# A change to a kernel

A Trainium2 kernel in raw Bass. Each change is traced through the code before it is run; then its result is given, and at the end why.

## The inputs

From the reference program:

~~~python
D_MODEL = 1024
BATCH = 1
SEQ = 512
DEPTH = 1
HEAD_DIM = 64
D_MIX = D_MODEL
A_HEADS = D_MIX // 2 // HEAD_DIM
A_KV = A_HEADS // 4
B_HEADS = D_MIX // 2 // HEAD_DIM
B_KV = B_HEADS // 4
D_A = A_HEADS * HEAD_DIM
D_B = B_HEADS * HEAD_DIM
KV_A = A_KV * HEAD_DIM
KV_B = B_KV * HEAD_DIM
N_HEADS_TOTAL = A_HEADS + B_HEADS
SWA_WINDOW = 128
ATTN_BLOCK = 128
CMP_LEN = 32
CMP_STRIDE = 16
CMP_HIDDEN = 256
SEL_LEN = 64
SEL_TOPK = 16
NSA_WINDOW = 512
NSA_Q_CHUNK = 32
N_NSA_BRANCHES = 3
N_BUCKETS = 32
MAX_DISTANCE = 128
FORCE_BONUS = 1e4
EPS = 1e-6
PROJ_SIZES = (D_A, KV_A, KV_A, D_A,
              D_B, KV_B, KV_B, KV_B, KV_B, KV_B, KV_B, D_B, B_HEADS * N_NSA_BRANCHES)
D_PROJ = sum(PROJ_SIZES)
CONV_WIDTH = D_MODEL
CONV_K = 3
RET_HEADS = 4
RET_QK_DIM = D_MODEL // RET_HEADS
RET_V_DIM = 2 * RET_QK_DIM
RET_QK = RET_HEADS * RET_QK_DIM
RET_V = RET_HEADS * RET_V_DIM
CHUNK = 128
ROPE_BASE = 10000.0
D_FF = -(-8 * D_MODEL // (3 * 256)) * 256
def setup_inputs(seed=0):
    out = dict(first_inputs(seed))
    for name, value in second_inputs(seed + 1).items():
        if name != "x":
            out[name + "_2"] = value
    return out
def setup_inputs(seed=0):
    import zlib
    import numpy as np
    out = dict(_drawn_inputs(seed))
    spreads = {}
    factors = {'b_ada': 8.0,
     'norm_gain': 3.95,
     'b_nsa_gate': 8.0,
     'q_gain_a': 8.0,
     'k_gain_a': 8.0,
     'sinks': 32.564,
     'q_gain_b': 8.0,
     'k_gain_cmp': 8.0,
     'k_gain_sel': 8.0,
     'k_gain_win': 8.0,
     'cmp_pos_k': 8.0,
     'w_cmp_k1': 3.727,
     'w_cmp_k2': 3.877,
     'rel_bias': 2.795,
     'g_ret_2': 14.527,
     'g_ffn_2': 5.334}
    for name, (base, spread) in spreads.items():
        noise = np.random.default_rng([zlib.crc32(name.encode()), seed]).standard_normal(out[name].shape)
        drawn = base * np.exp(spread * noise) if base else spread * noise
        out[name] = __import__('jax').numpy.asarray(drawn.astype(out[name].dtype))
    for name, factor in factors.items():
        out[name] = (out[name] * factor).astype(out[name].dtype)
    return out
~~~

## The kernel

This version passes the check below. Parts that the changes do not touch are left out, as marked.

~~~python
from contextlib import ExitStack
import numpy as np
import concourse.bass as bass
from concourse import mybir
F32 = mybir.dt.float32
F32R = mybir.dt.float32r
ACT = mybir.ActivationFunctionType
ALU = mybir.AluOpType
AX = mybir.AxisListType.X
P = 128
S = 512
NI = S // P
D = 1024
KT = D // P
SLOTS = 4
AHEAD = 2
HD = 64
EPS = 1e-6
BIG = 1e30
LINE = 384
NC_PAD = 32
# ... lines 22 to 24 left out
D_FF = 2816
FT = D_FF // P
KC, VC, KA, VA, KS, VS, KW, VW, QA, QB, ZA, ZB = 0, 1, 2, 3, 4, 5, 6, 7, 8, 12, 16, 20
IN_COLS = [1792, 1920, 512, 640, 2048, 2176, 2304, 2432]
Q_COLS = [0, 1280]
Z_COLS = [768, 2560]
GB_COL = 3072
GA_COL, GR_COL = 9216, 10240
# ... lines 33 to 42 stand in the diff
NORM_GROUPS = [(0, 4), (4, 8), (8, 11)]
BCAST_AT = {19: (0, 1, 2), 20: (3, 4, 5), 21: (6, 7, 8), 22: (9, 10)}
NORM_O = [O_WO, O_O, O_DOWN]
RS_BANK = [4, 5, 6, 4]
# ... lines 47 to 53 left out
        self.i, self.branch = divmod(self.group, 3)
# ... lines 55 to 57 left out
        self.width = P * blocks
        self.first_block = self.i + 1 - blocks
# ... lines 60 to 64 left out
class Own:
    def __init__(self, eng, sem):
        self.eng, self.sem, self.base, self.n, self.it, self.per = eng, sem, 0, 0, None, 0
# ... lines 68 to 71 left out
    def wait(self):
        v = self.base + self.n
        self.eng.wait_ge(self.sem, v if self.it is None else self.it * self.per + v)
    def begin(self, it, per, first=0):
        self.base += self.n
        self.n, self.it, self.per = 0, it, per
# ... lines 78 to 82 left out
        self.n, self.it = 0, None
def at(it, per, base):
    return base if it is None else it * per + base
def hybrid_block(nc, x, c, w_ada, b_ada, norm_gain, w_in, b_nsa_gate, q_gain_a, k_gain_a, sinks,
# ... lines 87 to 92 left out
    with ExitStack() as stack:
        KB = 1024
        BASE = 16512
        def sb(name, shape, kb, dt=F32):
            return nc.alloc_sbuf_tensor_at(name, shape, dt, offset=BASE + int(kb * KB))
# ... lines 98 to 103 left out
        def const(name, shape, dt=F32):
            t = sb(name, shape, c_at[0] / KB, dt)
            c_at[0] += (int(np.prod(shape[1:])) * 4 + 31) // 32 * 32
            return t
# ... lines 108 to 117 left out
        gains = const("gains", [P, 6])
        line_far = const("bias_far", [P, 8])
        nsink = const("sinks_negated", [P, 8])
        gate_bias = const("gate_bias", [P, 24])
        gates = const("branch_gates", [P, NI, 24])
        sumsq = const("sum_squares", [P, NI])
        msq = const("mean_squares", [P, NI])
        rstd = const("rstd", [P, NI])
# ... lines 126 to 131 stand in the diff
        cmask = const("compressed_mask", [P, NI, NC_PAD])
        cmin = const("compressed_min", [P, 2, 16])
        cden = const("compressed_sum", [P, 2, 16])
        ccoef = const("compressed_coefficient", [P, NI, 8])
        w2k = sb("w_cmp_k2_twice", [P, 2, 2, HD], 56)
        w2v = sb("w_cmp_v2", [P, 2, HD], 57)
        vbd = const("v_compressed_diagonal", [P, 2, 4 * HD])
# ... lines 139 to 149 left out
        R = 60
        x_t = sb("x_t", [P, KT, S], R + 131)
        x_tok = sb("x_tok", [P, NI, D], R)
        t_h = sb("t_h", [P, KT, S], R)
        ada = sb("w_ada_shift_scale", [P, KT, 2048], R + 16)
# ... lines 155 to 161 stand in the diff
        sqx = sb("sqx", [P, D], R + 83)
        onehot = sb("onehot", [33, 2, LINE], R + 87)
        band_a = sb("band_a", [P, 8, 256], R)
        band_b = sb("band_b", [P, 8, S], R + 8)
        w1 = sb("w_cmp1", [P, CMP_T, 256], R + 24)
        shifted = sb("shifted", [P, 2, S], R + 40)
        xp = sb("cmp_in", [P, CMP_T, 2, NC_PAD], R + 44)
# ... lines 169 to 177 stand in the diff
        pt = sb("probs_t", [P, 2, S], R + 28)
        ob = sb("out_b", [P, NI, S], R + 32)
        oa = sb("out_a", [P, S], R + 40)
        o_tmp = sb("out_tmp", [P, S], R + 42)
        y_f = sb("y_f", [P, 2, NI, P], R + 44)
        y_hi = sb("y_hi", [P, KT, S], R + 48, F32R)
        y_lo = sb("y_lo", [P, KT, S], R + 64, F32R)
# ... lines 185 to 231 left out
        act_lo = sb("act_lo", [P, FT, S], R + 44, F32R)
        y_out = sb("y_out", [P, KT, S], R + 99)
        out_tok = sb("out_tok", [P, NI, D], R)
        ps = nc.alloc_psum_tensor("ps", [P, 8, S], F32)
        raw_in = [sem(f"raw_in{s}") for s in range(SLOTS)]
        raw_in2 = [sem(f"raw_in2_{s}") for s in range(SLOTS)]
        hi_done, lo_done = sem("hi_done"), sem("lo_done")
# ... lines 239 to 247 stand in the diff
                 "spill_done lgexp_done delta_done af_done ah_done al_done "
                 "lgt_done strip_done rot_done qkh_done qkl_done vtr_mm vh_done vl_done rs_mm pm_done ph_done pl_done rpv_mm "
                 "hsum_done mu_mm sub_done hsq_done hssq_done rst_mm rms2_done rrs_done rbc_mm val_done rh_done rl_done "
                 "back_in pool_own2 ob_done decay_done hpair_done ret_ev far_done mg_done mh_done ml_done prod_done fh_done fl_done fin_mm fin_a fin_d out_done").split()
# ... lines 252 to 261 stand in the diff
            if first and o >= 4:
# ... lines 263 to 273 stand in the diff
            mm.then_inc(unit_done, 1)
        def act_convert(act, it, per, u, kts=KT):
            slot = u % SLOTS
            act.wait_ge(raw_in[slot], at(it, 4 * per, 16 * (u // SLOTS + 1)))
            if u < U_PAIRED:
                act.wait_ge(raw_in2[slot], at(it, 4 * per, 16 * (u // SLOTS + 1)))
            if u >= SLOTS:
                act.wait_ge(unit_done, at(it, per, u - 3))
            act.activation(whi[:, slot, 0:kts], raw[:, slot, 0:kts], ACT.Copy).then_inc(hi_done, 1)
        def dve_convert(dve, it, per, u, kts=KT):
            slot = u % SLOTS
            dve.wait_ge(hi_done, at(it, per, u + 1))
            nc.vector.tensor_tensor(wlo[:, slot, 0:kts], raw[:, slot, 0:kts], whi[:, slot, 0:kts].bitcast(F32),
                                    ALU.subtract).then_inc(lo_done, 1)
        def act_out(act, it, per, u, dst, o, func, scale=1.0):
            count = at(it, per, u + 1)
            apart(act, it)
            act.wait_ge(unit_done, count)
            act.activation(dst, ps[:, o % 4], func, scale=scale).then_inc(evac, 1)
# ... lines 293 to 301 left out
        w_in_v = w_in[0].rearrange("(k p) n -> p k n", p=P)
# ... lines 303 to 313 left out
        def _(sp):
            def rows(dst, first, src):
                sp.dma_start(dst[first:first + src.shape[0], :], src).then_inc(m["vec_in"], 16)
# ... lines 317 to 330 left out
            sp.dma_start(x_tok[:], x[0].rearrange("(i p) d -> p i d", p=P)).then_inc(m["x_in"], 16)
            for k in range(KT):
                sp.dma_start(ada[:, k], w_ada_v[:, k, 0:2048]).then_inc(ada_in[k // 2], 16)
            def load(it, per, u, src, kts=KT):
                slot = u % SLOTS
                if u >= SLOTS:
                    converted = at(it, per, u - 3)
                    apart(sp, it)
                    sp.wait_ge(hi_done, converted)
                    sp.wait_ge(lo_done, converted)
                sp.dma_start(raw[:, slot, 0:kts], src).then_inc(raw_in[slot], 16)
            def load_pair(u, dst, dst2, src, src2):
                if u >= SLOTS:
                    sp.wait_ge(hi_done, u - 3)
                    sp.wait_ge(lo_done, u - 3)
                sp.dma_start(dst, src).then_inc(raw_in[u % SLOTS], 16)
                sp.dma_start(dst2, src2).then_inc(raw_in2[u % SLOTS], 16)
            def load_halves(u, cut):
                r, w = raw[:, u % SLOTS], w_in_v[:, :, cut:cut + P]
# ... lines 350 to 356 stand in the diff
                load_halves(u, IN_COLS[u])
            for u in range(8, 16):
                a = Q_COLS[(u - 8) // 4] + (u % 4) * HD
                r = raw[:, u % SLOTS]
                load_pair(u, r[:, :, 0:HD], r[:, :, HD:P], w_in_v[:, :, a:a + HD],
                          w_in_v[:, :, a + 4 * HD:a + 5 * HD])
            for u in range(16, 24):
                a = Z_COLS[(u - 16) // 4] + (u % 4) * P
                if u < U_PAIRED:
# ... lines 366 to 371 stand in the diff
                for k in range(4):
                    load(it, 4, U_WO + k, w_out_v[:, :, wide(it * 512 + k * P)])
            with sp.Fori(0, 2) as it:
                for t in range(4):
                    for n, off in enumerate((0, 2048, 1024)):
                        load(it, 12, U_CONV + 3 * t + n, w_in2_v[:, :, wide(it * 512 + off + t * P)])
            with sp.Fori(0, 4) as it:
# ... lines 379 to 396 left out
            with sp.Fori(0, 2) as it:
                for k in range(8):
                    half = k % 2
# ... lines 400 to 407 left out
            with sp.Fori(0, 2) as it:
                for k in range(12):
                    t, part = divmod(k, 3)
                    kts = KT if part < 2 else FT - 2 * KT
                    load(it, 12, U_DOWN + k, w_d_v[:, 8 * part:8 * part + kts, wide(it * 512 + t * P)], kts)
            for i in range(NI):
                sp.wait_ge(m["fin_a"], i + 1)
                sp.wait_ge(m["fin_d"], i + 1)
                sp.dma_start(out[0].rearrange("(i p) d -> p i d", p=P)[:, i], out_tok[:, i]).then_inc(m["out_done"], 16)
            sp.wait_ge(m["out_done"], 16 * NI)
        @block.gpsimd
        def _(pool):
# ... lines 420 to 437 left out
            own(g.affine_select(out=half_sel[:, 0:1], in_=half_sel[:, 0:1], compare_op=ALU.is_ge, fill=0.0,
                                base=HD - 1, pattern=[[0, 1]], channel_multiplier=-1))
            own(g.affine_select(out=half_sel[:, 1:2], in_=half_sel[:, 1:2], compare_op=ALU.is_ge, fill=0.0,
                                base=-HD, pattern=[[0, 1]], channel_multiplier=1))
# ... lines 442 to 446 left out
            g.memset(ones1[:], 1.0).then_inc(m["consts"], 1)
# ... lines 448 to 451 left out
            pool.wait_ge(m["line_ev"], 16)
            pool.dma_start(line_dram, line[:]).then_inc(m["line_out"], 16)
            pool.wait_ge(m["line_out"], 16)
# ... lines 455 to 457 left out
            pool.dma_start(band_b[:, :, 256:512],
                           bass.AP(line_dram.tensor, 8 * LINE + 127, skew)).then_inc(m["band_in"], 16)
            for n, (w, t) in enumerate(((w_cmp_k1, KC), (w_cmp_v1, VC))):
# ... lines 461 to 463 left out
                pool.wait_ge(evac, t + 1)
                if n:
                    pool.wait_ge(m["xp_done"], 1)
                for half in range(2):
                    for l in range(2):
                        pool.dma_start(shifted[HD * l:HD * l + HD, half, 0:S - l],
                                       proj[HD * half:HD * half + HD, t, l:S]).then_inc(m["sh_in"], 16)
                if n == 0:
                    hrs = 0
                    for a, b in NORM_GROUPS:
                        hrs += 1
                        if hrs == 2:
                            pool.wait_ge(m["kms_done"], 1)
                            rsqrt(kc_rs[0:NC_PAD, :], kc_ms[0:NC_PAD, :], 2, NC_PAD).then_inc(m["krs_done"], 1)
                        pool.wait_ge(m["hms_done"], hrs)
                        rsqrt(rstd_h[:, 8 * a:8 * b], msq_h[:, 8 * a:8 * b], 8 * (b - a)).then_inc(m["hrs_done"], 1)
            def norm_rs(q):
                pool.wait_ge(nrm["ms_done"], q + 1)
                rsqrt(rstd[:], msq[:], NI).then_inc(nrm["rs_done"], 1)
            norm_rs(0)
            pool.dma_start(cos_t[:], rope_cos).then_inc(m["tab_in"], 16)
            pool.dma_start(sin_t[:], rope_sin).then_inc(m["tab_in"], 16)
            pool.wait_ge(nrm["t_done"], KT)
            pool.dma_start(x1_dram, x_t[:]).then_inc(m["spill_done"], 16)
            pool.wait_ge(m["al_done"], 8)
# ... lines 489 to 513 left out
            pool.wait_ge(m["rl_done"], 16)
# ... lines 515 to 518 left out
        def _(act):
            a = nc.scalar
            act.wait_ge(m["x_in"], 16)
            for i in range(NI):
                if i:
                    act.wait_ge(m["sumsq_done"], i)
                a.activation(sqx[:], x_tok[:, i], ACT.Square, accum_out=sumsq[:, i:i + 1]).then_inc(m["sumsq_done"], 1)
            act.wait_ge(m["col_done"], 1)
            a.activation(csilu[:], col[:, V_C:V_C + 8], ACT.Silu).then_inc(m["csilu_done"], 1)
            for k in range(KT):
                act.wait_ge(m["x_tr"], k + 1)
                a.activation(x_t[:, k], ps[:, k % 4], ACT.Copy).then_inc(m["x_ev"], 1)
            for h in range(16):
                act.wait_ge(m["line_mm"], h + 1)
# ... lines 533 to 543 stand in the diff
                a.activation(h_hi[:, k], t_h[:, k], ACT.Identity, bias=mod[:, k:k + 1]).then_inc(m["hh_done"], 1)
            for n in range(4):
                act_convert(act, None, 0, n + AHEAD)
                act_out(act, None, 0, n, proj[:, n], n, ACT.Copy)
# ... lines 548 to 552 left out
            def square(t):
                if t >= 4:
                    act.wait_ge(m["st_mm"], t - 3)
                else:
                    act.wait_ge(evac, NORM_TILES[t] + 1)
                a.activation(proj[:, 20 + t % 4], proj[:, NORM_TILES[t]], ACT.Square).then_inc(m["sq_done"], 1)
            for n in range(16, 24):
                act_convert(act, None, 0, n + AHEAD)
                if n == 20:
                    act.wait_ge(m["st_mm"], 11)
# ... lines 563 to 569 left out
                if n == 17:
                    act.wait_ge(m["c2_mm"], 1)
                    for g in range(2):
                        half = slice(g * HD, (g + 1) * HD)
                        a.activation(kcmp[half, :], ps[half, 7, 128 + 32 * g:160 + 32 * g], ACT.Copy).then_inc(m["kc_ev"], 1)
                    act.wait_ge(m["kc_ev"], 2)
                    a.activation(kc_sq[:], kcmp[:], ACT.Square).then_inc(m["kcsq_done"], 1)
                if n == 21:
                    act.wait_ge(m["c1_mm"], 2)
                    for t in range(2):
# ... lines 580 to 585 stand in the diff
            act.wait_ge(m["gb_add"], 1)
            a.activation(gates[:], gates[:], ACT.Sigmoid).then_inc(m["gb_done"], 1)
            act.wait_ge(m["csub_done"], 1)
            a.activation(sc[:], sc[:], ACT.Exp, scale=-1.0).then_inc(m["cexp_done"], 1)
            act.wait_ge(m["ctr_mm"], 1)
            a.activation(pt[:, 0], ps[:, 2], ACT.Copy).then_inc(m["cpt_a"], 1)
            for s in range(STEPS):
# ... lines 593 to 602 left out
                if 0 <= t < N_ATT and t % 2 == 1:
# ... lines 604 to 607 left out
                    a.activation(pt[:, 1, 0:w], ps[:, 3, 0:w], ACT.Copy).then_inc(m["pt_a"], 1)
# ... lines 609 to 613 left out
                if i is not None:
                    for half in range(2):
                        act.wait_ge(m["yf_done"], 2 * i + half + 1)
                        a.activation(y_hi[:, 4 * half:4 * half + 4, i * P:(i + 1) * P], y_f[:, half],
                                     ACT.Copy).then_inc(m["yh_done"], 1)
            def out_and_square(it, per, u, per_o, o, q, t, scale):
# ... lines 620 to 622 left out
                act.wait_ge(nrm["x_done"], count)
                a.activation(t[:, 2 + o % 2], tile_of(x_t, it, per_o, o - NORM_O[q]), ACT.Square).then_inc(nrm["xsq_done"], 1)
            def round_norm(q, dst, t):
                for k in range(KT):
                    act.wait_ge(nrm["t_done"], q * KT + k + 1)
                    a.activation(dst[:, k], t[:, k], ACT.Copy).then_inc(nrm["h_done"], 1)
# ... lines 629 to 635 left out
            with act.Fori(0, 2) as it:
                for t in range(4):
# ... lines 638 to 643 left out
                    a.activation(tile_of(a_hi, it, 4, t), tt[:, t % 2], ACT.Copy).then_inc(m["ah_done"], 1)
# ... lines 645 to 651 left out
            with act.Fori(0, RET_HEADS) as it:
                def p_round(j):
                    act.wait_ge(m["pm_done"], at(it, 4, j + 1))
                    a.activation(p_hi[:, j], p_f[:, j % 2], ACT.Copy).then_inc(m["ph_done"], 1)
                def v_round(t):
                    act.wait_ge(m["vtr_mm"], at(it, 4, t + 1))
                    a.activation(v_hi[:, :, t * P:(t + 1) * P],
                                 ps[:, 4 + t].rearrange("p (j e) -> p j e", j=NI), ACT.Copy).then_inc(m["vh_done"], 1)
                for k in range(8):
# ... lines 661 to 666 left out
                    if k in (3, 5):
                        dst = q_hi if k == 3 else k_hi
                        act.wait_ge(m["rot_done"], at(it, 2, (k - 1) // 2))
                        for t in range(2):
                            a.activation(dst[:, t], rot_o[:, t], ACT.Copy).then_inc(m["qkh_done"], 1)
# ... lines 672 to 677 left out
                for t in range(4):
# ... lines 679 to 681 left out
                    a.activation(tile_of(ret, it, 4, t), ps[:, PV_BANK[t]], ACT.Copy).then_inc(m["ret_ev"], 1)
            with act.Fori(0, 2) as it:
                for k in range(12):
# ... lines 685 to 698 left out
                    if n == 5:
                        for t in range(4):
# ... lines 701 to 703 left out
                            a.activation(tile_of(ret_hi, it, 8, 4 * hh + t), (val2, val3)[t % 2][:],
                                         ACT.Copy).then_inc(m["rh_done"], 1)
            with act.Fori(0, 2) as it:
                for k in range(8):
                    act_convert(act, it, 8, U_YR + k + AHEAD)
                    if k % 2:
# ... lines 710 to 713 left out
                        a.activation(tile_of(m_hi, it, 4, k // 2), mg_t[:], ACT.Copy).then_inc(m["mh_done"], 1)
# ... lines 715 to 719 left out
            with act.Fori(0, FT // 2) as it:
                for t in range(2):
# ... lines 722 to 728 left out
                    a.activation(tile_of(act_hi, it, 2, t), tt[:, 4], ACT.Copy).then_inc(m["fh_done"], 1)
            for k in range(24):
                t, part = divmod(k, 3)
# ... lines 732 to 735 left out
            for i in range(NI):
                act.wait_ge(m["fin_mm"], 2 * i + 2)
                a.activation(out_tok[:, i, 512:1024], ps[:, 2 * (i % 2) + 1], ACT.Copy).then_inc(m["fin_a"], 1)
        @block.vector
        def _(dve):
            v = nc.vector
            own = Own(dve, m["dve_own"])
            dve.wait_ge(m["col_t"], 1)
# ... lines 744 to 747 left out
            v.tensor_scalar(gains[:, 2:6], col[:, V_GAIN + 2:V_GAIN + 6], -1.0, None, ALU.mult).then_inc(m["col_done"], 1)
            dve.wait_ge(m["csilu_done"], 1)
            for k in range(KT):
# ... lines 751 to 762 left out
                if k == 1:
                    dve.wait_ge(m["sumsq_done"], NI)
# ... lines 765 to 774 left out
            dve.wait_ge(m["x_ev"], KT)
# ... lines 776 to 779 left out
            for k in range(KT):
                dve.wait_ge(m["hh_done"], k + 1)
                v.scalar_tensor_tensor(out=h_lo[:, k], in0=t_h[:, k], scalar=mod[:, k:k + 1], in1=h_hi[:, k].bitcast(F32),
# ... lines 783 to 790 stand in the diff
                for k in (2 * n, 2 * n + 1):
                    if k == 0:
                        own(v.tensor_scalar(acc_g[:], ada_g[:, 0], csilu[:, 0:1], None, ALU.mult))
# ... lines 794 to 804 left out
            def cmp_input(n):
# ... lines 806 to 811 left out
                for half in range(2):
                    src = bass.AP(shifted[:].tensor, shifted[:, half, 0:1].offset,
                                  [list(shifted[:].ap[0]), [2, CMP_T], [16, NC_PAD - 1]])
                    pos = pos_col[:, n * CMP_T:(n + 1) * CMP_T].unsqueeze(2).to_broadcast([P, CMP_T, NC_PAD - 1])
                    ins = v.tensor_tensor(xp[:, :, half, 0:NC_PAD - 1], src, pos, ALU.add)
                    if half == 0:
                        own(ins)
                    else:
                        ins.then_inc(m["xp_done"], 1)
            def head_norm(t):
# ... lines 822 to 827 stand in the diff
            dve.wait_ge(m["band_in"], 32)
            dve.wait_ge(m["far_done"], 1)
            v.tensor_copy(band_b[:, :, 0:256], line_far[:].unsqueeze(2).to_broadcast([P, 8, 256])).then_inc(m["band_fill"], 1)
            for n in range(16, 24):
                dve_convert(dve, None, 0, n + AHEAD)
# ... lines 833 to 835 left out
                if n < 19:
                    a, b = NORM_GROUPS[n - 16]
                    dve.wait_ge(m["st_mm"], b)
                    v.tensor_scalar(msq_h[:, 8 * a:8 * b], ps[:, 4, 8 * a:8 * b], EPS, None, ALU.add).then_inc(m["hms_done"], 1)
                if n == 17:
                    dve.wait_ge(m["kst_mm"], 1)
# ... lines 842 to 852 stand in the diff
                    dve.wait_ge(m["c2_mm"], 2)
                    own.wait()
                    for g in range(2):
                        for j in range(4):
# ... lines 857 to 872 stand in the diff
            own(v.tensor_reduce(cmin[:].rearrange("p g q -> p (g q)"), flat, AX, ALU.min))
            own.wait()
            own(v.tensor_scalar(cmin[:], cmin[:], BIG / 10, None, ALU.min))
            own.wait()
            v.tensor_tensor(flat, flat, cmin[:].rearrange("p g q -> p (g q)").unsqueeze(2).to_broadcast([P, 32, NC_PAD]),
                            ALU.subtract).then_inc(m["csub_done"], 1)
# ... lines 879 to 885 left out
            dve.wait_ge(m["gb_done"], 1)
# ... lines 887 to 892 left out
            for i in range(NI):
                dve.wait_ge(m["co_mm"], i + 1)
                v.tensor_tensor(ob[:, i].rearrange("p (h d) -> p h d", h=8),
                                ps[:, 4 + i].rearrange("p (h d) -> p h d", h=8),
                                ccoef[:, i].unsqueeze(2).to_broadcast([P, 8, HD]), ALU.mult).then_inc(m["co_done"], 1)
            dve.wait_ge(m["co_done"], NI)
            for s in range(STEPS):
                if s < N_ATT:
                    u = att(s)
                    G = s // 8
# ... lines 903 to 911 left out
                    if s % 8 == 7 and u.branch == 0:
                        dve.wait_ge(m["s_bias"], s + 1)
                        v.tensor_tensor(sink_arg[:].rearrange("p (g j) -> p j g", g=2),
                                        row_min[:, G % 2].rearrange("p (j g) -> p j g", g=2),
                                        nsink[:].rearrange("p (g j) -> p j g", g=2), ALU.subtract).then_inc(m["arg_done"], 1)
# ... lines 917 to 923 left out
                if s % 8 == 1 and s > 8:
                    G = s // 8 - 1
                    i, branch = divmod(G, 3)
# ... lines 927 to 942 left out
                    ins = v.tensor_tensor(dst[:].rearrange("p (h d) -> p h d", h=8), heads,
                                          cf.unsqueeze(2).to_broadcast([P, 8, HD]), ALU.mult).then_inc(m["comb_done"], 1)
# ... lines 945 to 948 left out
                if i is not None:
                    for half in range(2):
                        dve.wait_ge(m["ytr_mm"], i + 1)
                        if i:
                            dve.wait_ge(m["yl_done"], 2 * i - 1 + half)
                        z = (ZA, ZB)[half]
                        v.tensor_tensor(y_f[:, half], ps[:, 6 + half].rearrange("p (t d) -> p t d", t=4),
                                        proj[:, z:z + 4, i * P:(i + 1) * P], ALU.mult).then_inc(m["yf_done"], 1)
                    for half in range(2):
                        dve.wait_ge(m["yh_done"], 2 * i + half + 1)
                        rows = slice(4 * half, 4 * half + 4)
                        v.tensor_tensor(y_lo[:, rows, i * P:(i + 1) * P], y_f[:, half],
                                        y_hi[:, rows, i * P:(i + 1) * P].bitcast(F32), ALU.subtract).then_inc(m["yl_done"], 1)
            def residual(it, per, o, q, t, x_of):
                dve.wait_ge(evac, at(it, per, o + 1))
                n = o - NORM_O[q]
                v.tensor_tensor(tile_of(x_t, it, per, n), t[:, o % 2], tile_of(x_of, it, per, n),
                                ALU.add).then_inc(nrm["x_done"], 1)
                dve.wait_ge(nrm["xsq_done"], at(it, per, q * KT + n + 1))
                if n or it is not None:
                    dve.wait_ge(nrm["ss_done"], at(it, per, q * (KT + 1) + n + 1))
                v.tensor_tensor(t[:, 4], t[:, 4], t[:, 2 + o % 2], ALU.add).then_inc(nrm["ss_done"], 1)
            def norm(q, gain, t, lo, hi, gap=None):
                dve.wait_ge(nrm["nst_mm"], q + 1)
                v.tensor_scalar(msq[:], ps[:, 4, 0:NI], 1.0 / D, EPS, ALU.mult, ALU.add).then_inc(nrm["ms_done"], 1)
                dve.wait_ge(nrm["nbc_mm"], q + 1)
# ... lines 975 to 980 left out
                        v.tensor_tensor(lo[:, k], t[:, k], hi[:, k].bitcast(F32), ALU.subtract).then_inc(nrm["l_done"], 1)
# ... lines 982 to 1133 left out
                                            tile_of(ret_hi, it, 8, 4 * hh + t).bitcast(F32), ALU.subtract).then_inc(m["rl_done"], 1)
# ... lines 1135 to 1181 left out
            for k in range(24):
                t, part = divmod(k, 3)
# ... lines 1184 to 1192 left out
        def _(pe):
            def trans(dst, src, parts=P):
                return pe.transpose(dst, src, ident[0:parts, 0:parts])
            def blk(i):
                return slice(i * P, (i + 1) * P)
# ... lines 1198 to 1202 left out
            pe.wait_ge(m["consts"], 1)
            pe.wait_ge(m["vec_in"], VEC_DMAS * 16)
            trans(ps[:, 7, 0:N_VEC], vec[0:N_VEC, :], N_VEC)
            trans(ps[:, 7, P:P + 2 * CMP_T], vec2[:], 2 * CMP_T).then_inc(m["col_t"], 1)
            pe.wait_ge(m["x_in"], 16)
            for k in range(KT):
                if k >= 4:
                    pe.wait_ge(m["x_ev"], k - 3)
                for i in range(NI):
                    mm = trans(ps[:, k % 4, blk(i)], x_tok[:, i, blk(k)])
                mm.then_inc(m["x_tr"], 1)
            pe.wait_ge(m["onehot_in"], 32)
            pe.wait_ge(m["pool_own"], 1)
            for h in range(16):
                if h >= 3:
                    pe.wait_ge(m["line_ev"], h - 2)
                pe.matmul(ps[:, 4 + h % 3, 0:LINE], rel[:, h:h + 1].to_broadcast([33, P]), onehot[:, h // 8],
                          start=True, stop=True).then_inc(m["line_mm"], 1)
            pe.wait_ge(m["line_ev"], 16)
# ... lines 1222 to 1233 left out
            for n in range(4):
                pe_unit(pe, None, 0, n, 0, n, h_hi, h_lo, hi_sem=m["hh_done"] if n == 0 else None,
                        lo_sem=m["hl_done"] if n == 0 else None)
# ... lines 1237 to 1241 left out
            def head_stats(t):
                pe.wait_ge(m["sq_done"], t + 1)
# ... lines 1244 to 1246 left out
                mm.then_inc(m["st_mm"], 1)
# ... lines 1248 to 1256 left out
            for n in range(16, 24):
                pe_unit(pe, None, 0, n, 0, n, h_hi, h_lo)
                if n < 19:
                    if n > 16:
                        pe.wait_ge(m["hms_done"], n - 16)
# ... lines 1262 to 1271 left out
                if n == 17:
                    pe.wait_ge(m["kcsq_done"], 1)
                    pe.matmul(ps[0:NC_PAD, 7, 448:450], kc_sq[:], half_sel[:], start=True, stop=True).then_inc(m["kst_mm"], 1)
# ... lines 1275 to 1279 left out
                for t in BCAST_AT.get(n, ()):
                    group = [a <= t < b for a, b in NORM_GROUPS].index(True)
                    pe.wait_ge(m["hrs_done"], group + 1)
                    if t >= 2:
                        pe.wait_ge(m["qk_done"], t - 1)
                    for i in range(NI):
                        for g in range(2):
                            n_h = 8 * t + 2 * i + g
                            mm = row_on_half(g, 5 + t % 2, blk(i), rstd_h[:, n_h:n_h + 1])
                    mm.then_inc(m["bc_mm"], 1)
# ... lines 1290 to 1296 stand in the diff
                    for g in range(2):
                        for t in range(2):
                            mm = pe.matmul(ps[:, 7, 320 + HD * g:384 + HD * g],
# ... lines 1300 to 1302 left out
            pe.wait_ge(m["qk_done"], len(NORM_TILES))
            for n, t in enumerate((VA, VS, VW)):
                if n == 2:
                    pe.wait_ge(m["vbd_done"], 8)
# ... lines 1307 to 1328 stand in the diff
                for i in range(NI):
                    mm = trans(ps[:, 2 + g, blk(i)], sc[:, g, blk(i)])
            mm.then_inc(m["ctr_mm"], 1)
            pe.wait_ge(m["cpt_a"], 1)
            pe.wait_ge(m["cpt_d"], 1)
            pe.wait_ge(m["gb_add"], 1)
            pe.wait_ge(m["vt_ev"], 3)
            for i in range(NI):
                for g in range(2):
                    mm = pe.matmul(ps[:, 4 + i, 256 * g:256 * g + 256], pt[:, g, blk(i)], vbd[:, g], start=True, stop=True)
                mm.then_inc(m["co_mm"], 1)
            for s in range(STEPS):
                if s < N_ATT:
# ... lines 1342 to 1351 stand in the diff
                    pe.wait_ge(m["s_exp"], t + 1)
                    if t == 0:
                        pe.wait_ge(m["ctr_mm"], 1)
                    if t >= 2:
                        pe.wait_ge(m["pt_a" if t % 2 else "pt_d"], t // 2)
                    for b in range(att(t).width // P):
                        mm = trans(ps[:, 2 + t % 2, blk(b)], sc[:, t % 2, blk(b)])
# ... lines 1359 to 1374 left out
                if i is not None:
# ... lines 1376 to 1379 left out
                    for half, o in enumerate((oa, ob[:, i])):
                        for b in range(4):
                            mm = trans(ps[:, 6 + half, blk(b)], o[:, blk(b)])
                    mm.then_inc(m["ytr_mm"], 1)
            def norm(q, t, scratch):
                pe.wait_ge(nrm["ss_done"], q * (KT + 1) + KT + 1)
                for i in range(NI):
                    mm = pe.matmul(ps[:, 4, i:i + 1], scratch[:, 4, blk(i)], ones1[:], start=True, stop=True)
                mm.then_inc(nrm["nst_mm"], 1)
                pe.wait_ge(nrm["rs_done"], q + 1)
                rows_bc(5).then_inc(nrm["nbc_mm"], 1)
            pe.wait_ge(m["yh_done"], 2 * NI)
# ... lines 1392 to 1411 stand in the diff
                    for j in range(NI):
                        mm = trans(ps[:, 4 + t, blk(j)], v_t[:, t % 2, blk(j)])
                    mm.then_inc(m["vtr_mm"], 1)
                def scores(j):
                    for n, (k, q) in enumerate(((k_hi, q_hi), (k_lo, q_hi), (k_hi, q_lo))):
# ... lines 1417 to 1439 left out
            with pe.Fori(0, 2) as it:
                for k in range(12):
# ... lines 1442 to 1446 left out
                    if n == 2:
                        pe.wait_ge(m["hssq_done"], at(it, 2, hh + 1))
                        column_sums(5, head_ssq, NI).then_inc(m["rst_mm"], 1)
# ... lines 1450 to 1478 stand in the diff
                if i >= 2:
                    pe.wait_ge(m["fin_d"], i - 1)
                    pe.wait_ge(m["fin_a"], i - 1)
                for half in range(2):
                    for k in range(4):
                        mm = trans(ps[:, 2 * (i % 2) + half, blk(k)], y_out[:, 4 * half + k, blk(i)])
# ... lines 1485 to 1527 left out
~~~

## The check

Each version is built for the chip and then run in the instruction-level simulator with its race detector on. The run must end, and the outputs must be finite and agree with the reference within bounds. A version can fail by a data race, a semaphore race, a deadlock, NaN or inf, wrong values, a read of memory that it has not written, or a refusal by the build. The simulator fills memory that was never written with NaN and refuses most reads of bytes that still belong to an earlier tile. The race detector takes semaphore waits and drains, with what follows from them, as order. Queue order serves between TensorE's matmuls and transposes, except in the row-tile case below; on another engine it does not order a compute instruction's write after an earlier compute instruction's read, whatever the distance. It also counts as data races, when nothing orders them, two engines on one PSUM bank and 32-partition quadrant, reads included; two matmuls from different row tiles of one tiling mode into one bank and quadrant; and two Pool instructions in which different Q7 cores both read or both write the same 16 partitions, the cores being counted from each operand's start partition. A wait on an engine's compute instruction covers its earlier compute instructions. Most reads of SBUF or PSUM bytes last written under another tensor's name are refused, padding included.

## Change 1, to the kernel above

~~~diff
--- before.py
+++ after.py
@@ -33,10 +33,10 @@
 V_C, V_ADA, V_NORM, V_CONV, V_RET, V_MIX, V_FFN, V_FIN, V_GAIN = 0, 8, 32, 40, 64, 80, 88, 96, 104
 N_VEC = 110
 VEC_DMAS = 22
-U_IN, U_Z, U_WO, U_CONV, U_YA, U_QKV, U_GATE, U_YR, U_O, U_FF, U_DOWN = (
-    0, 16, 24, 32, 56, 72, 104, 128, 144, 152, 196)
-O_IN, O_Z, O_WO, O_CONV, O_YA, O_QKV, O_GATE, O_YR, O_O, O_FF, O_DOWN = (
-    0, 16, 24, 32, 56, 72, 104, 128, 136, 144, 188)
+U_IN, U_Z, U_GB, U_WO, U_CONV, U_YA, U_QKV, U_GATE, U_YR, U_O, U_FF, U_DOWN = (
+    0, 16, 24, 25, 33, 57, 73, 105, 129, 145, 153, 197)
+O_IN, O_Z, O_GB, O_WO, O_CONV, O_YA, O_QKV, O_GATE, O_YR, O_O, O_FF, O_DOWN = (
+    0, 16, 24, 25, 33, 57, 73, 105, 129, 137, 145, 189)
 U_PAIRED = 18
 NORM_TILES = [QA, QA + 1, QA + 2, QA + 3, QB, QB + 1, QB + 2, QB + 3, KA, KS, KW]
 NORM_GAINS = [0, 0, 0, 0, 1, 1, 1, 1, 2, 4, 5]
@@ -126,6 +126,7 @@
         msq_h = const("head_mean_squares", [P, 88])
         rstd_h = const("head_rstd", [P, 88])
         kcmp = const("k_compressed", [P, NC_PAD])
+        kcz = const("k_compressed_by_group", [P, 2, NC_PAD])
         kc_sq = const("k_compressed_squared", [P, NC_PAD])
         kc_ms = const("k_compressed_mean_squares", [P, 2])
         kc_rs = const("k_compressed_rstd", [P, 2])
@@ -155,7 +156,7 @@
         ada_g = sb("w_ada_gate", [P, KT, D], R + 95)
         acc = sb("ada_sum", [P, 2048], 40)
         acc_g = sb("ada_sum_gate", [P, D], R + 90)
-        line = sb("bias_lines", [P, 16, LINE], 16)
+        line = sb("bias_lines", [P, 16, LINE], R + 95)
         rel = sb("rel_bias_sb", [33, 16], R + 80)
         vec = sb("vec", [P, P], R + 81)
         vec2 = sb("vec2", [2 * CMP_T, P], R + 82)
@@ -169,9 +170,8 @@
         h_hi = sb("h_hi", [P, KT, S], R + 48, F32R)
         h_lo = sb("h_lo", [P, KT, S], R + 64, F32R)
         proj = sb("proj", [P, 24, S], R + 80)
-        gb_raw = sb("gate_w", [P, KT, 24], R + 128)
-        gb_hi = sb("gate_w_hi", [P, KT, 24], R + 128.75, F32R)
-        gb_lo = sb("gate_w_lo", [P, KT, 24], R + 129.5, F32R)
+        ka0 = sb("k_local_group0", [P, S], R + 128)
+        gb_t = sb("gates_t", [P, S], R + 44)
         hid = sb("cmp_hidden", [P, 2, 64], R + 130.25)
         hid_v = sb("cmp_hidden_v", [P, 2, 2, 4, NC_PAD], R + 24)
         sc = sb("scores_sb", [P, 2, S], R + 24)
@@ -239,9 +239,9 @@
         unit_done = sem("unit_done")
         evac = sem("evac")
         names = ("dve_own pool_own vec_in misc_in x_in adag_in onehot_in line_out band_in w1_in sh_in "
-                 "gbw_in tab_in consts csilu_done col_t col_done x_tr x_ev sumsq_done line_mm line_ev "
+                 "tab_in consts csilu_done col_t col_done x_tr x_ev sumsq_done line_mm line_ev "
                  "rms_in rms_rs rms_bc ada_done mod_mm mod_done th_done hh_done hl_done adag_done modg_mm "
-                 "band_fill sq_done st_mm hms_done hrs_done bc_mm qk_done gb_cv gb_cl gb_mm gb_add gb_done "
+                 "band_fill sq_done st_mm hms_done hrs_done bc_mm qk_done gb_mm gb_add gb_done "
                  "xp_done c1_mm hid_done c2_mm kc_ev kcsq_done kst_mm kms_done krs_done kbc_mm kcmp_done vbd_done "
                  "vt_mm vt_ev cs_mm csub_done cexp_done ctr_mm cpt_d cpt_a co_mm co_done "
                  "s_mm s_bias s_exp t_mm pt_d pt_a pv_mm comb_done arg_done sinkexp_done ytr_mm yf_done yh_done yl_done "
@@ -252,10 +252,11 @@
         m = {n: sem(n) for n in names}
         ada_in = [sem(f"ada_in{k}") for k in range(KT // 2)]
         nrm = {n: sem(n) for n in ("x_done xsq_done ss_done nst_mm ms_done rs_done nbc_mm t_done h_done l_done").split()}
+        k_group0 = (ka0[:], proj[:, KC], proj[:, VC])
         def gate_of(branch):
             return gates[:].rearrange("p i (h b) -> p i h b", b=3)[:, :, :, branch]
         def pe_unit(pe, it, per, u, per_o, o, mov_hi, mov_lo, kts=KT, k0=0, first=True, last=True,
-                    hi_sem=None, lo_sem=None, lo_all=None):
+                    hi_sem=None, lo_sem=None, base=0):
             slot, bank = u % SLOTS, ps[:, o % 4]
             pe.wait_ge(hi_done, at(it, per, u + 1))
             pe.wait_ge(lo_done, at(it, per, u + 1))
@@ -263,11 +264,9 @@
                 pe.wait_ge(evac, at(it, per_o, o - 3))
             passes = ((whi, mov_hi, hi_sem), (wlo, mov_hi, None), (whi, mov_lo, lo_sem))
             for n, (w, mov, ready) in enumerate(passes):
-                if n == 2 and lo_all is not None:
-                    pe.wait_ge(*lo_all)
                 for k in range(kts):
                     if ready is not None:
-                        pe.wait_ge(ready, k + 1)
+                        pe.wait_ge(ready, base + k0 + k + 1)
                     mm = pe.matmul(bank, w[:, slot, k], mov[:, k0 + k],
                                    start=first and n == 0 and k == 0,
                                    stop=last and n == 2 and k == kts - 1)
@@ -350,7 +349,7 @@
                 load_pair(u, r[:, 0:4], r[:, 4:8], w[:, 0:4], w[:, 4:8])
             for u in range(4):
                 load_halves(u, IN_COLS[u])
-            sp.dma_start(gb_raw[:], w_in_v[:, :, GB_COL:GB_COL + 24]).then_inc(m["gbw_in"], 16)
+            sp.wait_ge(m["line_out"], 16)
             for k in range(0, KT, 4):
                 sp.dma_start(ada_g[:, k:k + 4], w_ada_v[:, k:k + 4, 2048:3072]).then_inc(m["adag_in"], 16)
             for u in range(4, 8):
@@ -366,6 +365,7 @@
                     load_halves(u, a)
                 else:
                     load(None, 0, u, w_in_v[:, :, a:a + P])
+            load(None, 0, U_GB, w_in_v[:, :, GB_COL + 24 - P:GB_COL + 24])
             def wide(n):
                 return bass.ds(n, P)
             with sp.Fori(0, 2) as it:
@@ -533,11 +533,8 @@
                 a.activation(line[:, h], ps[:, 4 + h % 3, 0:LINE], ACT.Copy).then_inc(m["line_ev"], 1)
             act.wait_ge(m["line_ev"], 16)
             a.activation(line_far[:], line[:, 8:16, 0:1].rearrange("p h n -> p (h n)"), ACT.Copy).then_inc(m["far_done"], 1)
-            act.wait_ge(m["line_out"], 16)
             act_convert(act, None, 0, 0)
             act_convert(act, None, 0, 1)
-            act.wait_ge(m["gbw_in"], 16)
-            a.activation(gb_hi[:], gb_raw[:], ACT.Copy).then_inc(m["gb_cv"], 1)
             act.wait_ge(m["mod_done"], 1)
             for k in range(KT):
                 act.wait_ge(m["th_done"], k + 1)
@@ -580,6 +577,8 @@
                         hidden = ps[:, 7, 192 + 64 * t:256 + 64 * t].rearrange("p (g n) -> p g n", g=2)
                         a.activation(hid_v[:, t], hidden.unsqueeze(2).to_broadcast([P, 2, 4, NC_PAD]),
                                      ACT.Silu).then_inc(m["hid_done"], 1)
+            act_convert(act, None, 0, U_GB + AHEAD)
+            act_out(act, None, 0, U_GB, gb_t[:], O_GB, ACT.Copy)
             for n, t in enumerate((VA, VS, VW)):
                 act.wait_ge(m["vt_mm"], n + 1)
                 a.activation(proj[:, t], ps[:, 5 + n], ACT.Copy).then_inc(m["vt_ev"], 1)
@@ -783,8 +782,6 @@
                                        op0=ALU.add, op1=ALU.subtract).then_inc(m["hl_done"], 1)
                 if k < AHEAD:
                     dve_convert(dve, None, 0, k)
-            dve.wait_ge(m["gb_cv"], 1)
-            v.tensor_tensor(gb_lo[:], gb_raw[:], gb_hi[:].bitcast(F32), ALU.subtract).then_inc(m["gb_cl"], 1)
             dve.wait_ge(m["adag_in"], 32)
             for n in range(4):
                 dve_convert(dve, None, 0, n + AHEAD)
@@ -822,6 +819,15 @@
                 dve.wait_ge(m["bc_mm"], t + 1)
                 tile = proj[:, NORM_TILES[t]]
                 g = NORM_GAINS[t]
+                if t >= 8:
+                    low, high = slice(0, HD), slice(HD, P)
+                    own(v.scalar_tensor_tensor(out=k_group0[t - 8][low, :], in0=tile[low, :], scalar=gains[low, g:g + 1],
+                                               in1=ps[low, 5 + t % 2], op0=ALU.mult, op1=ALU.mult))
+                    v.scalar_tensor_tensor(out=tile[high, :], in0=tile[high, :], scalar=gains[high, g:g + 1],
+                                           in1=ps[high, 5 + t % 2], op0=ALU.mult, op1=ALU.mult).then_inc(m["qk_done"], 1)
+                    own.wait()
+                    own(v.memset(tile[low, :], 0.0))
+                    return
                 v.scalar_tensor_tensor(out=tile, in0=tile, scalar=gains[:, g:g + 1], in1=ps[:, 5 + t % 2],
                                        op0=ALU.mult, op1=ALU.mult).then_inc(m["qk_done"], 1)
             cmp_input(0)
@@ -842,11 +848,17 @@
                     v.tensor_scalar(kc_ms[0:NC_PAD, :], ps[0:NC_PAD, 7, 448:450], EPS, None, ALU.add).then_inc(m["kms_done"], 1)
                 if n == 19:
                     dve.wait_ge(m["kbc_mm"], 1)
-                    v.scalar_tensor_tensor(out=kcmp[:], in0=kcmp[:], scalar=gains[:, 3:4], in1=ps[:, 7, 480:512],
-                                           op0=ALU.mult, op1=ALU.mult).then_inc(m["kcmp_done"], 1)
+                    own(v.memset(kcz[:], 0.0))
+                    own.wait()
+                    for g in range(2):
+                        half = slice(g * HD, (g + 1) * HD)
+                        v.scalar_tensor_tensor(out=kcz[half, g], in0=kcmp[half, :], scalar=gains[half, 3:4],
+                                               in1=ps[half, 7, 480:512], op0=ALU.mult, op1=ALU.mult).then_inc(m["kcmp_done"], 1)
                     cmp_input(1)
                 if n == 20:
                     own(v.memset(vbd[:], 0.0))
+                    for k0 in k_group0:
+                        own(v.memset(k0[HD:P, :], 0.0))
                 for t in BCAST_AT.get(n, ()):
                     head_norm(t)
                 if n == 22:
@@ -857,16 +869,17 @@
                             part = slice(32 * j, 32 * j + 32)
                             v.tensor_copy(vbd[part, g, j * HD:(j + 1) * HD],
                                           ps[part, 7, 320 + g * HD:384 + g * HD]).then_inc(m["vbd_done"], 1)
+            dve_convert(dve, None, 0, U_GB + AHEAD)
             dve.wait_ge(m["gb_mm"], 1)
             bias4 = gate_bias[:].unsqueeze(1).to_broadcast([P, NI, 24])
             own.wait()
-            v.tensor_tensor(gates[:], ps[:, 4, 96:192].rearrange("p (i n) -> p i n", i=NI), bias4,
+            v.tensor_tensor(gates[:], ps[:, 4].rearrange("p (i n) -> p i n", i=NI)[:, :, P - 24:P], bias4,
                             ALU.add).then_inc(m["gb_add"], 1)
             dve.wait_ge(m["cs_mm"], 1)
             for g in range(2):
                 for i in range(NI):
                     own(v.tensor_tensor(sc[:, g, i * P:(i + 1) * P].rearrange("p (j n) -> p j n", j=4),
-                                        ps[:, g, i * P:(i + 1) * P].rearrange("p (j n) -> p j n", j=4),
+                                        ps[:, i // 2].rearrange("p (i j g n) -> p i j g n", i=2, j=4, g=2)[:, i % 2, :, g],
                                         cmask[:, i].unsqueeze(1).to_broadcast([P, 4, NC_PAD]), ALU.add))
             own.wait()
             flat = sc[:].rearrange("p g (q n) -> p (g q) n", n=NC_PAD)
@@ -1290,7 +1303,7 @@
                 if n == 21:
                     pe.wait_ge(m["w1_in"], 32)
                     pe.wait_ge(m["xp_done"], 2)
-                    pe.wait_ge(m["kcmp_done"], 1)
+                    pe.wait_ge(m["kcmp_done"], 2)
                     cmp_hidden(1, 192)
                 if n == 22:
                     pe.wait_ge(m["hid_done"], 3)
@@ -1307,22 +1320,17 @@
                 for i in range(NI):
                     mm = trans(ps[:, 5 + n, blk(i)], proj[:, t, blk(i)])
                 mm.then_inc(m["vt_mm"], 1)
-            pe.wait_ge(m["gb_cl"], 1)
+            pe_unit(pe, None, 0, U_GB, 0, O_GB, h_hi, h_lo)
             pe.wait_ge(m["hms_done"], 3)
+            pe.wait_ge(evac, O_GB + 1)
             for i in range(NI):
-                for n, (h, w) in enumerate(((h_hi, gb_hi), (h_lo, gb_hi), (h_hi, gb_lo))):
-                    for k in range(KT):
-                        mm = pe.matmul(ps[:, 4, 96 + 24 * i:120 + 24 * i], h[:, k, blk(i)], w[:, k],
-                                       start=n == 0 and k == 0, stop=n == 2 and k == KT - 1)
+                mm = trans(ps[:, 4, blk(i)], gb_t[:, blk(i)])
             mm.then_inc(m["gb_mm"], 1)
-            pe.wait_ge(evac, U_WO)
             for i in range(NI):
                 for j in range(4):
-                    for g in range(2):
-                        half = slice(g * HD, (g + 1) * HD)
-                        c = i * P + j * NC_PAD
-                        mm = pe.matmul(ps[:, g, c:c + NC_PAD], proj[half, QB + j, blk(i)], kcmp[half, :],
-                                       start=True, stop=True)
+                    c = (i % 2) * 256 + j * 2 * NC_PAD
+                    mm = pe.matmul(ps[:, i // 2, c:c + 2 * NC_PAD], proj[:, QB + j, blk(i)],
+                                   kcz[:].rearrange("p g n -> p (g n)"), start=True, stop=True)
             mm.then_inc(m["cs_mm"], 1)
             pe.wait_ge(m["cexp_done"], 1)
             for g in range(2):
@@ -1342,10 +1350,10 @@
                     u = att(s)
                     if s >= 2:
                         pe.wait_ge(m["s_bias"], s - 1)
-                    half = slice(u.g * HD, (u.g + 1) * HD)
-                    q, k = (QB if u.branch else QA) + u.j, (KA, KS, KW)[u.branch]
-                    pe.matmul(ps[:, s % 2, 0:u.width], proj[half, q, blk(u.i)],
-                              proj[half, k, u.first_block * P:u.first_block * P + u.width],
+                    q = (QB if u.branch else QA) + u.j
+                    keys = proj[:, (KA, KS, KW)[u.branch]] if u.g else k_group0[u.branch]
+                    pe.matmul(ps[:, s % 2, 0:u.width], proj[:, q, blk(u.i)],
+                              keys[:, u.first_block * P:u.first_block * P + u.width],
                               start=True, stop=True).then_inc(m["s_mm"], 1)
                 t = s - 1
                 if 0 <= t < N_ATT:
@@ -1392,20 +1400,17 @@
             with pe.Fori(0, 2) as it:
                 for k in range(4):
                     pe_unit(pe, it, 4, U_WO + k, 4, O_WO + k, y_hi, y_lo,
-                            lo_all=(m["yl_done"], 2 * NI) if k == 0 else None)
+                            lo_sem=m["yl_done"] if k == 0 else None)
             norm(0, t_g, tt)
-            pe.wait_ge(nrm["h_done"], KT)
             with pe.Fori(0, 2) as it:
                 for k in range(12):
                     pe_unit(pe, it, 12, U_CONV + k, 12, O_CONV + k, g_hi, g_lo,
-                            lo_all=(nrm["l_done"], KT) if k == 0 else None)
+                            hi_sem=nrm["h_done"] if k == 0 else None, lo_sem=nrm["l_done"] if k == 0 else None)
             with pe.Fori(0, 4) as it:
                 for t in range(2):
                     pe_unit(pe, it, 4, U_YA + 2 * t, 4, O_YA + 2 * t, g_hi, g_lo)
-                    if t == 0:
-                        pe.wait_ge(m["ah_done"], KT)
                     pe_unit(pe, it, 4, U_YA + 2 * t + 1, 4, O_YA + 2 * t + 1, a_hi, a_lo,
-                            lo_all=(m["al_done"], KT) if t == 0 else None)
+                            hi_sem=m["ah_done"] if t == 0 else None, lo_sem=m["al_done"] if t == 0 else None)
             with pe.Fori(0, RET_HEADS) as it:
                 def v_trans(t):
                     pe.wait_ge(evac, at(it, 8, O_QKV + 5 + t))
@@ -1450,29 +1455,27 @@
                     if n == 4:
                         pe.wait_ge(m["rrs_done"], at(it, 2, hh + 1))
                         rows_bc(6).then_inc(m["rbc_mm"], 1)
-            pe.wait_ge(m["rh_done"], 2 * KT)
             with pe.Fori(0, 2) as it:
                 for k in range(8):
                     half = k % 2
                     pe_unit(pe, it, 8, U_YR + k, 4, O_YR + k // 2, ret_hi, ret_lo, k0=8 * half, first=half == 0,
-                            last=half == 1, lo_all=(m["rl_done"], 2 * KT) if k == 0 else None)
-            pe.wait_ge(m["mh_done"], KT)
+                            last=half == 1, hi_sem=m["rh_done"] if k < 2 else None, lo_sem=m["rl_done"] if k < 2 else None)
             with pe.Fori(0, 2) as it:
                 for k in range(4):
                     pe_unit(pe, it, 4, U_O + k, 4, O_O + k, m_hi, m_lo,
-                            lo_all=(m["ml_done"], KT) if k == 0 else None)
+                            hi_sem=m["mh_done"] if k == 0 else None, lo_sem=m["ml_done"] if k == 0 else None)
             norm(1, t_f, tt_o)
-            pe.wait_ge(nrm["h_done"], KT + KT)
             with pe.Fori(0, FT // 2) as it:
                 for k in range(4):
                     pe_unit(pe, it, 4, U_FF + k, 4, O_FF + k, f_hi, f_lo,
-                            lo_all=(nrm["l_done"], 2 * KT) if k == 0 else None)
-            pe.wait_ge(m["fh_done"], FT)
+                            hi_sem=nrm["h_done"] if k == 0 else None, lo_sem=nrm["l_done"] if k == 0 else None,
+                            base=KT)
             with pe.Fori(0, 2) as it:
                 for k in range(12):
                     t, part = divmod(k, 3)
                     pe_unit(pe, it, 12, U_DOWN + k, 4, O_DOWN + t, act_hi, act_lo, KT if part < 2 else FT - 2 * KT,
-                            8 * part, part == 0, part == 2, lo_all=(m["fl_done"], FT) if k == 0 else None)
+                            8 * part, part == 0, part == 2, hi_sem=m["fh_done"] if k < 3 else None,
+                            lo_sem=m["fl_done"] if k < 3 else None)
             norm(2, None, tt)
             pe.wait_ge(nrm["t_done"], 2 * KT + KT)
             for i in range(NI):
~~~

### Trace

1. Hunks in the diff's order.
 - Constants: `U_GB`/`O_GB` = 24 inserted; later bases rise by one.
 - `kcz` added, [P,2,32].
 - `line` moves from 16 to R+95.
 - `gb_raw`, `gb_hi`, `gb_lo` go; `ka0` at R+128 and `gb_t` at R+44 come.
 - Semaphores `gbw_in`, `gb_cv`, `gb_cl` go.
 - `k_group0` added; `pe_unit` loses `lo_all`, gains `base`, and waits `base + k0 + k + 1`.
 - SP: the gate load goes, `line_out` wait comes before `ada_g`; a `U_GB` load is added.
 - ACT: the `line_out` wait and gate rounding go; a convert for `U_GB + AHEAD` and an evacuation of unit 24 come.
 - DVE: `gb_lo` goes; `head_norm` splits K tiles; `kcz`, memsets, gate slice and compressed-score view change.
 - PE: `kcmp_done` 2, unit 24, transposes into bank 4, scores with full 128 partitions, local keys from `k_group0`.
 - PE tail: every `lo_all` becomes a per-tile `hi_sem`/`lo_sem`.

2. Constants. Units: 24 + 1 = 25 for `U_WO`, then +8 = 33, 57, 73, 105, 129, 145, 153, 197, each one above the old. Outputs: 25, 33, 57, 73, 105, 129, 137, 145, 189, likewise. `act_convert` and `dve_convert` for `U_GB + AHEAD` = 26 follow those for 25 at n = 23, so the chain has no gap. Counts agree.

3. `line` at R+95. Size is 16*384*4 = 24576 bytes, so R+95 to R+119. Neighbours: `acc_g` is R+90 to R+94, `onehot` ends at R+90, `sqx` at R+87. `ada_g` is 8*1024*4 = 32 KiB, R+95 to R+127, and overlaps it completely. Before the change `line` sat at 16, away from `ada_g`. Who reads `line`, and does the new wait cover every reader?
 - Reader one: Pool, `pool.dma_start(line_dram, line[:]).then_inc(m["line_out"], 16)`. SP's `sp.wait_ge(m["line_out"], 16)` covers it.
 - Reader two: ACT, `a.activation(line_far[:], line[:, 8:16, 0:1]..., ACT.Copy).then_inc(m["far_done"], 1)` after `act.wait_ge(m["line_ev"], 16)`.
 The first `ada_g` DMA writes [:,0:4], R+95 to R+111; the second R+111 to R+127. Head 8 of `line` begins at 8*1536 = 12 KiB, R+107, and heads 8 to 15 run to R+119. Both DMAs hit bytes that ACT reads.

4. Is the ACT read ordered before the SP write by another route? SP waits `line_out` only; Pool's DMA was issued after `line_ev` ≥ 16, the sixteenth ACT line copy. The far copy comes after that copy on ACT and signals only `far_done`. The waiter printed for it is DVE, `dve.wait_ge(m["far_done"], 1)`, much later. The printed SP code before `ada_g` has loads of units 0 to 3, with u < SLOTS so no `hi_done` wait. Nothing on SP's path carries `far_done` or anything ACT does after `line_ev` 16. The removed `act.wait_ge(m["line_out"], 16)` stood after the far copy and would not have helped. So a DMA write and an ACT read of the same bytes are unordered: a write after read with no edge. In time the copy is short and the DMA has a fixed cost near 2 µs by the Trainium skill's DMA page, so values would likely survive, but the detector goes by order.

5. `gb_t` at R+44, 2 KiB, lies in `xp`. The last readers of `xp` are PE's `cmp_hidden(1, 192)`; ACT waits `c1_mm` 2 at n = 21 before `act_out` of unit 24. `y_f` later takes these bytes; DVE waits `gb_mm` before. Both close. `ka0` ends at R+130, below `hid` at R+130.25.

6. Unit 24 values. Columns 2968 to 3095, so the 24 gates are rows 104 to 127 of `gb_t`; after the transposes, `[:, :, P - 24:P]` picks them. Bank 4 columns 0 to 87 were read by DVE for `hms_done` 3, which PE waits for. Unit 24 uses bank 0, and `pe.wait_ge(evac, O_GB + 1)` = 25 orders the compressed scores in banks 0 and 1 behind its evacuation. Closed.

7. Split keys. `head_norm(8..10)`: low half goes to `ka0`, `proj[:, KC]`, `proj[:, VC]`; high half stays, and after `own.wait()` the low half is zeroed. Could PE see a half-zeroed tile 10? The `qk_done` of t = 10 precedes that memset, but PE waits `gb_add`, a later DVE instruction, before any score that reads the split keys. KC and VC high halves are cleared at n = 20; the `shifted` DMAs for both were consumed by `cmp_input(0)` and, at n = 19, `cmp_input(1)`, whose left-out lines should hold the `sh_in` wait. Group 0 then has queries times zero in the high half, which is finite.

8. `kcz`: memset, own wait, two half writes, two increments; PE waits 2. Columns (i%2)*256 + j*64 + g*32 match the DVE view `(i j g n)`. Closed.

9. PE tail, `lo_sem=m["yl_done"]` for unit 25. Does the k-th count mean tile k is complete? DVE writes `y_lo[:, rows, i * P:(i + 1) * P]`, with count 2i + half + 1: each count is four tiles by one 128-column block. The matmul k = 0 reads all 512 columns of `y_lo[:, 0]` and needs i = 3, half 0: count 7. It waits for `yl_done` ≥ 1. Tile 4 needs 8 and waits for 5.

10. Another order for that read? PE waits `yh_done` 8. ACT's eighth rounding follows `yf_done` 8, and DVE's last `y_f` write waited `yl_done` 6, so blocks 0 to 2 are covered. Counts 7 and 8 are not. `lo_done` for unit 25 is met before attention begins, since DVE converts it at n = 23. Hence writes of `y_lo` block 3 and the third-pass read have no edge until k = 6. The old `lo_all=(m["yl_done"], 2 * NI)` supplied it. Two passes of 8 matmuls make stale data unlikely in time, but order is absent.

11. The other per-tile waits. `h_done` and `l_done` count once per k in tile order; `base=KT` fits the second norm. `ah`, `mh` and `fh` are per tile in loop order; `k0` adds 8 for odd YR units and 8 or 16 for DOWN, matching counts to 16 and 22. These close as far as printed.

12. Weighing. Two unordered pairs stand on printed lines: ACT's far read of `line` against SP's `ada_g` DMA, met first, and `y_lo` block 3 against PE's third pass in unit 25. No circular wait appears: `line_out` depends on Pool and ACT lines that need nothing from SP after that point. The forecast is a data race, first on `line`/`ada_g`, with `y_lo` behind it.

Verdict before the run: it fails with a data race (chance of passing: 4 in 100).

### Result

The version failed with a data race.

~~~text
RaceCondition: Single-core race (core 0)
WRITE(w_ada_gate_98) without proper synchronization with prior op READ(bias_lines_101) which is Activation instruction #30, but this WRITE is only synchronized with Activation instructions through #29. The current op is SDMA packets on HWDGE queue of SP (qSPDynamicHW) engines 0,1,2,3,4,5,6,7,8,9,10,11,12,13,14,15 (#39 on engine 0).
Prior Instruction I-1338 : ACT Activation wait:S[line_ev]>=16 out=[dt.float32@bias_far_63_set:[[8, 128], [1, 8]]] in=[dt.float32@bias_lines_101_set+3072:[[6144, 128], [384, 8]], 0, 1, 0] func=ActivationFunctionType.Copy  update:S[far_done]++1
Current Instruction I-220 :  SP DMACopy wait:S[line_out]>=16 out=[dt.float32@w_ada_gate_98_set:[[8192, 128], [1024, 4], [1, 1024]]] in=[dt.float32@in_w_ada_dram_set+2048:[[3072, 128], [393216, 4], [1, 1024]]] queue=qSPDynamicHW mode=Copy oob_is_err=True cce_op=AluOpType.bypass single_packet=False ant_dge_precooked=True  update:S[adag_in]+=16
~~~

## Trying a fix

Steps 3 and 4 found it: prior I-1338 is the far copy reading `line`, current I-220 the `ada_g` DMA, synchronized with Activation only through #29, short of #30. SP needs `far_done`. Steps 9 and 10 name the likewise unordered `y_lo`; its third pass needs `yl_done` 8.

~~~diff
--- before.py
+++ after.py
@@ -257,5 +257,5 @@
             return gates[:].rearrange("p i (h b) -> p i h b", b=3)[:, :, :, branch]
         def pe_unit(pe, it, per, u, per_o, o, mov_hi, mov_lo, kts=KT, k0=0, first=True, last=True,
-                    hi_sem=None, lo_sem=None, base=0):
+                    hi_sem=None, lo_sem=None, base=0, least=0):
             slot, bank = u % SLOTS, ps[:, o % 4]
             pe.wait_ge(hi_done, at(it, per, u + 1))
@@ -267,5 +267,5 @@
                 for k in range(kts):
                     if ready is not None:
-                        pe.wait_ge(ready, base + k0 + k + 1)
+                        pe.wait_ge(ready, max(least, base + k0 + k + 1))
                     mm = pe.matmul(bank, w[:, slot, k], mov[:, k0 + k],
                                    start=first and n == 0 and k == 0,
@@ -351,4 +351,5 @@
                 load_halves(u, IN_COLS[u])
             sp.wait_ge(m["line_out"], 16)
+            sp.wait_ge(m["far_done"], 1)
             for k in range(0, KT, 4):
                 sp.dma_start(ada_g[:, k:k + 4], w_ada_v[:, k:k + 4, 2048:3072]).then_inc(m["adag_in"], 16)
@@ -1401,5 +1402,5 @@
                 for k in range(4):
                     pe_unit(pe, it, 4, U_WO + k, 4, O_WO + k, y_hi, y_lo,
-                            lo_sem=m["yl_done"] if k == 0 else None)
+                            lo_sem=m["yl_done"] if k == 0 else None, least=2 * NI)
             norm(0, t_g, tt)
             with pe.Fori(0, 2) as it:
~~~

`far_done` needs only `line_ev` 16, which `line_out` already needs, so SP gains no cycle. `least=2 * NI` raises all eight waits on `yl_done` to 8, the exact total DVE gives, and leaves every other unit at its per-tile count. What remains is in left-out lines: room for `kcz` among the constants, the `sh_in` wait before KC and VC are cleared, and banks or scratch parities tied to the old output numbers. A pass is likely. Chance of passing: 79 in 100.

The patched version passed the check.

The patched version passes; it was not run on a chip. The `far_done` wait cures the reported race. `least=2 * NI` holds unit 25's third pass for all of `y_lo`, while its first two passes may still overlap DVE's last subtractions; only per-tile starts that the counts never justified go. No run tested this hunk alone. The forecast's remaining risks concerned left-out lines.

## Why change 1 failed

The deciding rule is the check's: semaphore waits and drains, with what follows from them, give order, so an overwrite from elsewhere must be ordered in that way after each reader. Before the change `line` stood at 16, clear of `ada_g`.

The Trainium skill's architecture page calls unsynchronised concurrent access to the same memory a real hazard. Whether a chip would be harmed is unclear: the short copy starts at the `line_ev` count that releases Pool's DMA, whose completion SP awaits, so it would likely finish first.

The trace in hindsight. The trace's forecast was right, and steps 3 and 4 decided it. Step 10 is false at "have no edge until k = 6": k = 6 reads a tile of half 1, whose block 3 is written at count 8, while the wait there is 7, so only k = 7 is covered. The failing run stopped before the `y_lo` fault, and no run shows it alone; it rests on the printed counts. The patched version closes it with 8 at every k. Step 7 rested on left-out lines for the `sh_in` wait.

To carry over. When a buffer is moved under another, list every reader of the old contents and check that the overwrite is ordered after each one, by semaphore waits or drains, with what follows from them. When a full-count wait becomes a per-tile wait, check that each awaited count is reached only after every write to the bytes read behind it.
